# HGRN2 bidirectional mixer: the intra-chunk scores of the two directions are added before one value product, with the forward scores kept in DRAM and the buffers of `Block` rearranged

A Trainium2 kernel in Tile, reviewed for correctness before it was run.

## The reference

~~~python
import jax
import jax.numpy as jnp
from jax import lax
import numpy as np
D_MODEL = 1024
BATCH = 1
SEQ = 2048
DEPTH = 1
GRID_W = 64
CTX_LEN = 256
EPS = 1e-6
HGRN_HEADS = 4
HGRN_DK = 128
HGRN_DV = 128
HGRN_W = HGRN_HEADS * HGRN_DK
HGRN_VW = HGRN_HEADS * HGRN_DV
HGRN_CHUNK = 64
SGU_HEADS = 4
SGU_HEAD_DIM = 128
SGU_W = SGU_HEADS * SGU_HEAD_DIM
SGU_CHUNK = 128
ROWS_PER_CHUNK = SGU_CHUNK // GRID_W
MIX_W = HGRN_VW + SGU_W
IN_W = 3 * HGRN_W + 2 * HGRN_VW + 2 * SGU_W
SPLIT_POINTS = (HGRN_W, 2 * HGRN_W, 3 * HGRN_W, 3 * HGRN_W + HGRN_VW,
                3 * HGRN_W + 2 * HGRN_VW, 3 * HGRN_W + 2 * HGRN_VW + SGU_W)
N_GROUPS = 4
EXPERTS_PER_GROUP = 8
N_EXPERTS = N_GROUPS * EXPERTS_PER_GROUP
TOP_K = 2
D_EXPERT = 512
MOE_BLOCK = 128
kernel_name = 'hybrid_hgrn2_sgu_hmoe_dit'
def rmsnorm(x, gain):
    xf = x.astype(jnp.float32)
    y = xf * lax.rsqrt(jnp.mean(xf * xf, axis=-1, keepdims=True) + EPS)
    return (y * gain.astype(jnp.float32)).astype(x.dtype)
def modulate(h, shift, scale):
    return h * (1 + scale) + shift
def flip(t):
    return jnp.flip(t, axis=1)
def _heads(t, n_heads):
    return t.astype(jnp.float32).reshape(t.shape[0], t.shape[1], n_heads, -1)
def forget_gate(z, lb):
    zf = z.astype(jnp.float32)
    lb = lb.astype(jnp.float32)
    log_f = jnp.logaddexp(jnp.log(lb), jnp.log1p(-lb) + jax.nn.log_sigmoid(zf))
    k = (1.0 - lb) * jax.nn.sigmoid(-zf)
    return log_f, k
def split_mixer_inputs(p, lb):
    q, z_fwd, z_bwd, i, g, u, v = jnp.split(p, SPLIT_POINTS, axis=-1)
    lf_fwd, k_fwd = forget_gate(z_fwd, lb[0])
    lf_bwd, k_bwd = forget_gate(z_bwd, lb[1])
    h = HGRN_HEADS
    return (_heads(q, h), _heads(i, h), _heads(lf_fwd, h), _heads(k_fwd, h),
            _heads(lf_bwd, h), _heads(k_bwd, h), g, u, v)
def hgrn_chunk(q, k, v, log_f, s0):
    b, l = q.shape[0], q.shape[1]
    n = l // HGRN_CHUNK
    def blocks(t):
        return t.reshape(b, n, HGRN_CHUNK, t.shape[2], t.shape[3])
    q, k, v, log_f = blocks(q), blocks(k), blocks(v), blocks(log_f)
    cum = jnp.cumsum(log_f, axis=2)
    ref = cum[:, :, HGRN_CHUNK // 2 - 1][:, :, None]
    tot = cum[:, :, -1]
    scores = jnp.einsum('bnihd,bnjhd->bnhij', q * jnp.exp(cum - ref), k * jnp.exp(ref - cum))
    lower_tri = jnp.tril(jnp.ones((HGRN_CHUNK, HGRN_CHUNK), dtype=bool))
    scores = jnp.where(lower_tri, scores, 0.0)
    o_intra = jnp.einsum('bnhij,bnjhe->bnihe', scores, v)
    u = jnp.einsum('bnjhd,bnjhe->nbhde', k * jnp.exp(tot[:, :, None] - cum), v)
    decay = jnp.exp(tot).transpose(1, 0, 2, 3)
    def step(s, inp):
        d, un = inp
        return d[..., None] * s + un, s
    s_final, s_start = lax.scan(step, s0, (decay, u))
    o_inter = jnp.einsum('bnihd,nbhde->bnihe', q * jnp.exp(cum), s_start)
    return (o_intra + o_inter).reshape(b, l, q.shape[3], v.shape[4]), s_final
def hgrn_final_state(k, v, log_f):
    cum = jnp.cumsum(log_f, axis=1)
    return jnp.einsum('blhd,blhe->bhde', k * jnp.exp(cum[:, -1:] - cum), v)
def hgrn_bidirectional(q, i, lf_f, k_f, lf_b, k_b, s0_f, s0_b):
    o_f, s_f = hgrn_chunk(q, k_f, i, lf_f, s0_f)
    o_b, s_b = hgrn_chunk(flip(q), flip(k_b), flip(i), flip(lf_b), s0_b)
    return o_f + flip(o_b), s_f, s_b
def head_rmsnorm(o, gain):
    o = o * lax.rsqrt(jnp.mean(o * o, axis=-1, keepdims=True) + EPS)
    return o.reshape(o.shape[0], o.shape[1], -1) * gain.astype(jnp.float32)
def spatial_gating(u, v, gain, w_s, b_s, n_chunks):
    b = u.shape[0]
    v = rmsnorm(v, gain).reshape(b, n_chunks, SGU_CHUNK, SGU_HEADS, SGU_HEAD_DIM)
    mixed = jnp.einsum('hij,bnjhd->bnihd', w_s, v) + b_s.T[None, None, :, :, None]
    return u * mixed.reshape(u.shape)
def mixer_output(o, g, u, v, n_chunks, hgrn_gain, sgu_gain, w_s, b_s, w_o):
    hg = (head_rmsnorm(o, hgrn_gain) * jax.nn.silu(g.astype(jnp.float32))).astype(g.dtype)
    sg = spatial_gating(jax.nn.gelu(u), jax.nn.gelu(v), sgu_gain, w_s, b_s, n_chunks)
    return jnp.concatenate([hg, sg], axis=-1) @ w_o
def hier_moe(h, w_group, b_group, w_router, b_router, w_gate, w_up, w_down):
    t, d = h.shape
    logits_g = (h @ w_group).astype(jnp.float32) + b_group.astype(jnp.float32)
    p_group = jax.nn.softmax(logits_g, axis=-1)
    g_sel = jnp.argmax(logits_g, axis=-1)
    p_sel = jnp.take_along_axis(p_group, g_sel[:, None], axis=-1)
    logits_e = ((h @ w_router).astype(jnp.float32) + b_router.astype(jnp.float32))
    logits_e = logits_e.reshape(t, N_GROUPS, EXPERTS_PER_GROUP)
    logits_in = jnp.take_along_axis(logits_e, g_sel[:, None, None], axis=1)[:, 0]
    top_logits, top_idx = lax.top_k(logits_in, TOP_K)
    combine = p_sel * jax.nn.softmax(top_logits, axis=-1)
    expert = (g_sel[:, None] * EXPERTS_PER_GROUP + top_idx).reshape(-1)
    n_slots = t * TOP_K
    order = jnp.argsort(expert)
    e_sorted = expert[order]
    tok_sorted = order // TOP_K
    counts = jax.ops.segment_sum(jnp.ones((n_slots,), jnp.int32), expert, num_segments=N_EXPERTS)
    padded = (counts + MOE_BLOCK - 1) // MOE_BLOCK * MOE_BLOCK
    pad_end = jnp.cumsum(padded)
    pad_start = pad_end - padded
    start = jnp.cumsum(counts) - counts
    dest = pad_start[e_sorted] + jnp.arange(n_slots) - start[e_sorted]
    n_blocks = -(-n_slots // MOE_BLOCK) + N_EXPERTS
    buf = jnp.zeros((n_blocks * MOE_BLOCK, d), h.dtype).at[dest].set(h[tok_sorted])
    block_expert = jnp.minimum(
        jnp.searchsorted(pad_end, jnp.arange(n_blocks) * MOE_BLOCK, side='right'), N_EXPERTS - 1)
    def expert_block(args):
        xb, e = args
        return (jax.nn.silu(xb @ w_gate[e]) * (xb @ w_up[e])) @ w_down[e]
    out = lax.map(expert_block, (buf.reshape(n_blocks, MOE_BLOCK, d), block_expert))
    y_sorted = out.reshape(-1, d)[dest] * combine.reshape(-1)[order][:, None].astype(h.dtype)
    return jax.ops.segment_sum(y_sorted, tok_sorted, num_segments=t)
def setup_inputs(seed: int = 0) -> dict:
    key = jax.random.key(seed)
    ks = jax.random.split(key, 24)
    d = D_MODEL
    def nrm(k, shape, scale):
        return jax.random.normal(k, shape, jnp.float32) * scale
    return {
        'x': nrm(ks[0], (BATCH, SEQ, d), 1.0),
        'c': nrm(ks[1], (BATCH, d), 1.0),
        'ctx': nrm(ks[2], (BATCH, CTX_LEN, d), 1.0),
        'c_ctx': nrm(ks[3], (d,), 1.0),
        'norm1': 1.0 + nrm(ks[4], (DEPTH, d), 0.02),
        'norm2': 1.0 + nrm(ks[5], (DEPTH, d), 0.02),
        'w_mod': nrm(ks[6], (DEPTH, d, 6 * d), 0.5 * d ** -0.5),
        'b_mod': nrm(ks[7], (DEPTH, 6 * d), 0.02),
        'w_in': nrm(ks[8], (DEPTH, d, IN_W), d ** -0.5),
        'lb_logits': nrm(ks[9], (DEPTH, 2, HGRN_W), 0.5),
        'hgrn_norm': 1.0 + nrm(ks[10], (DEPTH, HGRN_VW), 0.02),
        'sgu_norm': 1.0 + nrm(ks[11], (DEPTH, SGU_W), 0.02),
        'sgu_w': nrm(ks[12], (DEPTH, SGU_HEADS, SGU_CHUNK, SGU_CHUNK), SGU_CHUNK ** -0.5),
        'sgu_b': 1.0 + nrm(ks[13], (DEPTH, SGU_HEADS, SGU_CHUNK), 0.02),
        'w_out': nrm(ks[14], (DEPTH, MIX_W, d), MIX_W ** -0.5),
        'w_group': nrm(ks[15], (DEPTH, d, N_GROUPS), d ** -0.5),
        'b_group': nrm(ks[16], (DEPTH, N_GROUPS), 0.01),
        'w_router': nrm(ks[17], (DEPTH, d, N_EXPERTS), d ** -0.5),
        'b_router': nrm(ks[18], (DEPTH, N_EXPERTS), 0.01),
        'w_gate': nrm(ks[19], (DEPTH, N_EXPERTS, d, D_EXPERT), d ** -0.5),
        'w_up': nrm(ks[20], (DEPTH, N_EXPERTS, d, D_EXPERT), d ** -0.5),
        'w_down': nrm(ks[21], (DEPTH, N_EXPERTS, D_EXPERT, d), D_EXPERT ** -0.5),
        'final_norm': 1.0 + nrm(ks[22], (d,), 0.02),
    }
def reference(x, c, ctx, c_ctx, norm1, norm2, w_mod, b_mod, w_in, lb_logits, hgrn_norm,
              sgu_norm, sgu_w, sgu_b, w_out, w_group, b_group, w_router, b_router,
              w_gate, w_up, w_down, final_norm):
    b, l, d = x.shape
    rows = l // GRID_W
    n_lat_chunks = rows // ROWS_PER_CHUNK
    n_ctx_chunks = ctx.shape[1] // SGU_CHUNK
    lb_cum = jnp.cumsum(jax.nn.softmax(lb_logits.astype(jnp.float32), axis=0), axis=0)
    lower_bound = jnp.maximum(lb_cum - lb_cum[0:1], 0.0)
    s_zero = jnp.zeros((b, HGRN_HEADS, HGRN_DK, HGRN_DV), jnp.float32)
    y = ctx
    for layer in range(DEPTH):
        last = layer == DEPTH - 1
        mod_lat = jax.nn.silu(c) @ w_mod[layer] + b_mod[layer]
        mod_ctx = jax.nn.silu(c_ctx) @ w_mod[layer] + b_mod[layer]
        sh1, sc1, g1, sh2, sc2, g2 = jnp.split(mod_lat[:, None, :], 6, axis=-1)
        csh1, csc1, cg1, csh2, csc2, cg2 = jnp.split(mod_ctx[None, None, :], 6, axis=-1)
        p_lat = modulate(rmsnorm(x, norm1[layer]), sh1, sc1) @ w_in[layer]
        p_ctx = modulate(rmsnorm(y, norm1[layer]), csh1, csc1) @ w_in[layer]
        q, i, lf_f, k_f, lf_b, k_b, g, u, v = split_mixer_inputs(p_lat, lower_bound[layer])
        cq, ci, clf_f, ck_f, clf_b, ck_b, cg, cu, cv = split_mixer_inputs(p_ctx, lower_bound[layer])
        if last:
            s_f = hgrn_final_state(ck_f, ci, clf_f)
            s_b = hgrn_final_state(flip(ck_b), flip(ci), flip(clf_b))
        else:
            co, s_f, s_b = hgrn_bidirectional(cq, ci, clf_f, ck_f, clf_b, ck_b, s_zero, s_zero)
            out_ctx = mixer_output(co, cg, cu, cv, n_ctx_chunks, hgrn_norm[layer], sgu_norm[layer],
                                   sgu_w[layer], sgu_b[layer], w_out[layer])
            y = y + cg1 * out_ctx
        lo, _, _ = hgrn_bidirectional(q, i, lf_f, k_f, lf_b, k_b, s_f, s_b)
        out_lat = mixer_output(lo, g, u, v, n_lat_chunks, hgrn_norm[layer], sgu_norm[layer],
                               sgu_w[layer], sgu_b[layer], w_out[layer])
        x = x + g1 * out_lat
        moe_w = (w_group[layer], b_group[layer], w_router[layer], b_router[layer],
                 w_gate[layer], w_up[layer], w_down[layer])
        h2_lat = modulate(rmsnorm(x, norm2[layer]), sh2, sc2).reshape(-1, d)
        if last:
            f_lat = hier_moe(h2_lat, *moe_w).reshape(b, l, d)
        else:
            h2_ctx = modulate(rmsnorm(y, norm2[layer]), csh2, csc2).reshape(-1, d)
            f_all = hier_moe(jnp.concatenate([h2_lat, h2_ctx], axis=0), *moe_w)
            f_lat = f_all[: b * l].reshape(b, l, d)
            y = y + cg2 * f_all[b * l:].reshape(y.shape)
        x = x + g2 * f_lat
    return rmsnorm(x, final_norm)
_first_inputs = setup_inputs
def setup_inputs(seed=0):
    import zlib
    import numpy as np
    out = dict(_first_inputs(seed))
    spreads = {}
    factors = {}
    for name, (base, spread) in spreads.items():
        noise = np.random.default_rng([zlib.crc32(name.encode()), seed]).standard_normal(out[name].shape)
        drawn = base * np.exp(spread * noise) if base else spread * noise
        out[name] = jnp.asarray(drawn.astype(out[name].dtype))
    for name, factor in factors.items():
        out[name] = (out[name] * factor).astype(out[name].dtype)
    return out
_narrow_inputs = setup_inputs
def setup_inputs(seed=0):
    out = dict(_narrow_inputs(seed))
    wider = {'ctx': 12.0,
     'c_ctx': 12.0,
     'norm1': 5.77,
     'norm2': 5.01,
     'hgrn_norm': 12.0,
     'sgu_norm': 11.19,
     'sgu_b': 11.7,
     'b_group': 12.0,
     'b_router': 11.02,
     'final_norm': 3.18}
    for name, times in wider.items():
        mean = out[name].mean()
        out[name] = (mean + times * (out[name] - mean)).astype(out[name].dtype)
    return out
_drawn_inputs = setup_inputs
def setup_inputs(seed=0):
    import zlib
    import numpy as np
    out = dict(_drawn_inputs(seed))
    spreads = {}
    factors = {'ctx': 8.0, 'c_ctx': 8.0, 'b_group': 3.314}
    for name, (base, spread) in spreads.items():
        noise = np.random.default_rng([zlib.crc32(name.encode()), seed]).standard_normal(out[name].shape)
        drawn = base * np.exp(spread * noise) if base else spread * noise
        out[name] = jnp.asarray(drawn.astype(out[name].dtype))
    for name, factor in factors.items():
        out[name] = (out[name] * factor).astype(out[name].dtype)
    return out
~~~

## The kernel before

This version passed the check below.

Parts that the change does not touch are left out, as marked.

~~~python
from contextlib import ExitStack, nullcontext
import concourse.bass as bass
import concourse.tile as tile
from concourse import mybir
from concourse.masks import make_identity
F32 = mybir.dt.float32
F32R = mybir.dt.float32r
BF16 = mybir.dt.bfloat16
I32 = mybir.dt.int32
U8 = mybir.dt.uint8
AF = mybir.ActivationFunctionType
ALU = mybir.AluOpType
AX = mybir.AxisListType
PSUM = bass.MemoryType.PSUM
DRAM = bass.MemoryType.DRAM
P = 128
D = 1024
KD = D // P
T = 2048
NT = T // P
NB = T // 512
TC = 256
W = 512
H = 4
C = 64
NG = 4
NE = 32
EPS = 1e-6
MINB, MAXB, STEP = T * 2 // P, T * 2 // P + NE - 1, 4
NJ = MAXB + 3
EXP_AND_LN = 6
LAG = 2
CQ, CZF, CZB, CI, CG, CU, CV = (512 * n for n in range(7))
def lines(pool, shape, dt=F32, **kw):
# ... lines 35 to 37 left out
    t = pool.tile([shape[0], -(-n // 32) * 32], dt, **kw)[:, :n]
# ... lines 39 to 41 left out
class Mixer:
    def __init__(self, tc, ctx, I, dram):
        self.tc, self.nc, self.I, self.ctx = tc, tc.nc, I, ctx
        self.dram = dram
# ... lines 46 to 63 left out
    def constants(self):
        nc, I = self.nc, self.I
        cp = self.cp = self.ctx.enter_context(self.tc.tile_pool(name="cp", bufs=1))
        self.ident = cp.tile([P, P], F32, name="ident")
        make_identity(nc, self.ident)
        self.ones = cp.tile([P, P], F32, name="ones")
        nc.gpsimd.memset(self.ones, 1.0)
        self.onesr = cp.tile([P, P], F32R, name="onesr")
        nc.vector.tensor_copy(self.onesr, self.ones)
        self.nhalf = cp.tile([P, 1], F32, name="nhalf")
        nc.gpsimd.memset(self.nhalf, -0.5)
        self.epsc = cp.tile([P, 1], F32, name="epsc")
        nc.gpsimd.memset(self.epsc, EPS)
        self.colT = cp.tile([P, 64], F32, name="colT")[:, :44]
        self.silT = cp.tile([P, KD, 2], F32, name="silT")
        self.A1 = cp.tile([P, KD, 2], F32, name="A1")
        self.B1 = cp.tile([P, KD, 2], F32, name="B1")
    def columns(self, mp):
        nc, I = self.nc, self.I
        rows = mp.tile([44, P], F32, name="rows")
# ... lines 84 to 92 left out
    def modulation(self, mp, norm):
        nc, I = self.nc, self.I
        acc = [self.psum("mm") for _ in range(3)]
        last = mp.tile([P, 2, 512], F32, name="last")
        x, up = [], []
        pt = self.psum("t1")
        for k in range(KD):
# ... lines 100 to 103 left out
            w = mp.tile([P, 4, 512], F32, name="wmod", bufs=6)
# ... lines 105 to 119 left out
            for n in range(3):
                if k == KD - 1 and n == 2:
                    for m in range(4):
                        for j in range(2):
                            c = 2 * (12 + m) + j
                            nc.tensor.matmul(pt[:, c : c + 1], last[:, j, m * P : (m + 1) * P], self.ones[:, :1], start=True, stop=True)
                nc.tensor.matmul(acc[n][:2], self.silT[:, k], w[:, n], start=k == 0, stop=k == KD - 1)
        row = mp.tile([2, 1536], F32, name="modrow")
# ... lines 128 to 134 left out
        m = mp.tile([P, 2 * KD, 2], F32, name="modT")
# ... lines 136 to 140 left out
    def psum(self, tag):
        t = self.pp.tile([P, 512], F32, tag=tag, name="ps_" + tag, bufs=self.pbufs[tag])
        return t
    def h_norm(self, pool, src):
        nc = self.nc
        x = pool.tile([P, D], F32, tag="x", name="x", bufs=3)
        nc.sync.dma_start(x, src)
        h = pool.tile([P, KD, P], F32, tag="h", name="h", bufs=3)
# ... lines 149 to 171 left out
    def w_nat(self, pool, c0, pieces=4):
        nc = self.nc
        hi, lo = [], []
        def more():
            g = len(hi)
            st = pool.tile([P, 2, W], F32, tag="wst", name="wst", bufs=2)
            nc.sync.dma_start(st, self.I["w_in"][0, g * 256 : (g + 1) * 256, c0 : c0 + W].rearrange("(k p) n -> p k n", p=P))
            hi.append(pool.tile([P, 2, W], F32R, tag=f"wnh{g}", name="wnh", bufs=1))
            lo.append(pool.tile([P, 2, W], F32R, tag=f"wnl{g}", name="wnl", bufs=1))
# ... lines 181 to 184 left out
    def context(self, xp, cp, np_, prepare):
        nc, I, tc = self.nc, self.I, self.tc
        cth = cp.tile([P, KD, TC], F32R, name="cth")
        ctl = cp.tile([P, KD, TC], F32R, name="ctl")
        tri = cp.tile([P, 2, P], F32, name="tri")
# ... lines 190 to 194 left out
        with tc.tile_pool(name="mod", bufs=1, reuse_waits="tile") as mp:
# ... lines 196 to 208 left out
        def gates(di, wh, wl):
            for t in range(2):
                ps = project(t, wh, wl)
                z = zs[di, t] = cp.tile([P, W], F32, name=f"z{di}{t}")
                nc.vector.tensor_copy(z, ps)
                e = cp.tile([P, W], F32, tag="e", name="e", bufs=1)
# ... lines 215 to 218 left out
                lf = lfs[di, t] = cp.tile([P, W], F32, name=f"lf{di}{t}")
                nc.vector.scalar_tensor_tensor(lf, z, 0.0, e, op0=ALU.min, op1=ALU.subtract)
        def keys(di):
            for t in range(2):
                ps = self.psum("t1")
                other = (t == 0) if di == 0 else (t == 1)
                nc.tensor.matmul(ps, tri[:, di], lfs[di, t], start=True, stop=not other)
                if other:
                    nc.tensor.matmul(ps, self.ones, lfs[di, 1 - t], start=False, stop=True)
                k = zs[di, t]
                nc.vector.tensor_tensor(k, lfs[di, t], k, op=ALU.subtract)
# ... lines 230 to 247 left out
        for t in range(2):
            ps = project(t, wh, wl)
            ic.append(cp.tile([P, W], F32, name=f"ic{t}"))
            nc.scalar.activation(ic[t], ps, AF.Copy)
        return wh, wl, (lambda: keys(1), lambda: state(0), lambda: state(1))
    def context_and_natural(self, hp):
        nc, I, tc = self.nc, self.I, self.tc
        self.hTh, self.hTl = [], []
        def latents(n):
            pool = hp.enter_context(tc.tile_pool(name=f"hp{n}", bufs=1, side="right", reuse_waits="tile"))
            self.hp.append(pool)
            for b in range(2 * n, 2 * n + 2):
                self.hTh.append(pool.tile([P, KD, 512], F32R, tag=f"hTh{b}", name=f"hTh{b}", bufs=1))
                self.hTl.append(pool.tile([P, KD, 512], F32R, tag=f"hTl{b}", name=f"hTl{b}", bufs=1))
        self.hp = []
        with tc.tile_pool(name="nat", bufs=1, reuse_waits="tile") as np_:
            with tc.tile_pool(name="xp", bufs=1, reuse_waits="tile") as xp:
# ... lines 265 to 269 left out
                with ExitStack() as cs:
                    cp = cs.enter_context(tc.tile_pool(name="ctxp", bufs=1, reuse_waits="tile"))
                    wh, wl, rest = self.context(xp, cp, np_, prepare)
                    for t in range(NT):
# ... lines 274 to 276 left out
                        i = xp.tile([P, W], F32, tag="i", name="i", bufs=2)
# ... lines 278 to 288 left out
            with tc.tile_pool(name="vp", bufs=1, reuse_waits="tile") as vp:
                gn = vp.tile([P, W], F32, name="gn")
                nc.sync.dma_start(gn, I["sgu_norm"].to_broadcast([P, W]))
                sb = vp.tile([P, W], F32, name="sb")
                nc.sync.dma_start(sb, I["sgu_b"].rearrange("o h i -> o (h i)").to_broadcast([P, W]))
                ws = vp.tile([P, H, P], F32, name="ws")
                nc.sync.dma_start(ws, I["sgu_w"][0].rearrange("h i j -> i h j"))
                wsT = vp.tile([P, H, P], F32, name="wsT")
# ... lines 297 to 301 left out
                def values(t):
                    ps = self.natural(t, wh, wl)
                    v = vp.tile([P, W], F32, tag="v", name="v", bufs=3)
                    nc.scalar.activation(v, ps, AF.Gelu_apprx_tanh)
                    sq = vp.tile([P, W], F32, tag="sq", name="sq", bufs=1)
# ... lines 307 to 311 left out
                def mixing(t, v):
                    pm = self.psum("t1")
                    for h in range(H):
                        hs = slice(h * P, (h + 1) * P)
                        nc.tensor.matmul(pm[:, hs], v[:, hs], wsT[:, h], start=True, stop=True)
                    m = vp.tile([P, W], F32, tag="m", name="m", bufs=2)
                    nc.vector.tensor_add(m, pm, sb)
                    out = self.mix_d[t // 4][:, :, t % 4 * P : (t % 4 + 1) * P]
                    nc.sync.dma_start(out.rearrange("h d t -> d h t"), m.rearrange("p (h t) -> p h t", h=H))
                before = None
                for t in range(NT):
                    v = values(t)
                    if t % 2:
                        self.split_w_out(vp, t // 2)
                    if before is not None:
                        mixing(t - 1, before)
                    before = v
                wq = self.w_col(CQ, vp, ("wos", "woh", "wol"))
                self.q(0, wq, vp.tile([P, W], F32, tag="v", name="qo", bufs=3))
                mixing(NT - 1, before)
    def natural(self, t, wh, wl):
        b, s = t // 4, slice(t % 4 * P, (t % 4 + 1) * P)
# ... lines 334 to 336 left out
    def w_col(self, c0, pool=None, tags=None):
        nc = self.nc
        if pool:
            st, hi, lo = (pool.tile([P, KD, P], t, tag=n, name="wq", bufs=1) for n, t in zip(tags, (F32, F32R, F32R)))
# ... lines 341 to 343 left out
        st = self.wp.tile([P, KD, P], F32, tag="cst", name="cst", bufs=1)
        nc.sync.dma_start(st, self.I["w_in"][0, :, c0 : c0 + P].rearrange("(k p) n -> p k n", p=P))
        hi = self.wp.tile([P, KD, P], F32R, tag="chi", name="chi", bufs=2)
        lo = self.wp.tile([P, KD, P], F32R, tag="clo", name="clo", bufs=2)
# ... lines 348 to 354 left out
    def q_phase(self):
        nc = self.nc
        with self.tc.tile_pool(name="qp", bufs=2, reuse_waits="tile") as qp:
            late = self.late_modulation(qp)
            for n in range(1, H * NB - LAG):
                for _ in range(3):
                    next(late, None)
# ... lines 362 to 364 left out
    def q(self, n, wq=None, q=None):
        h, b = n // NB, n % NB
        if n == 1 or n and b == 0:
            self.wq = self.w_col(CQ + h * P)
        ps = self.project(wq or self.wq, b)
        if q is None:
            q = self.wp.tile([P, 512], F32, tag="gate", name="qo", bufs=2)
        self.nc.scalar.activation(q, ps, AF.Copy)
        self.nc.sync.dma_start(self.q_d[h][b], q)
    def hgrn(self):
# ... lines 375 to 377 left out
        with tc.tile_pool(name="zc", bufs=1, reuse_waits="tile") as zc, ExitStack() as after:
# ... lines 379 to 381 left out
            zp = after.enter_context(tc.tile_pool(name="zp", bufs=2, reuse_waits="tile"))
            lf = lines(zc, [P, 8, C + 1], name="lf")
            sc = [zc.tile([P, 4, P], F32, name=f"sc{n}") for n in range(2)]
            for n in range(2):
                nc.gpsimd.memset(sc[n], 0.0)
            blocks = []
            for h in range(H):
                for di in range(2):
                    for b in range(NB) if di == 0 else reversed(range(NB)):
                        blocks.append(Block(self, zp, len(blocks), h, di, b, rmask, self.tris[di], lf, sc[len(blocks) % 2]))
            state = None
            for n in range(len(blocks) + 2):
                if n < len(blocks):
                    with tc.issue_after(self.exp_and_ln()) if n == 0 else nullcontext():
                        blocks[n].keys_and_queries()
                if 0 < n <= len(blocks):
                    x = blocks[n - 1]
                    if x.first:
                        state = zp.tile([P, P], F32, name="s0", bufs=2)
                        nc.sync.dma_start(state, self.s0_d[:, x.di, x.h * P : (x.h + 1) * P])
                    state = x.scores_and_states(state)
                if n == len(blocks):
                    self.y[7] = self.mixed(7)
                if n > 1:
                    blocks[n - 2].outputs()
                if n > len(blocks):
                    with tc.issue_after(self.exp_and_ln()):
                        for x in blocks[-2:]:
                            x.norm()
                    self.tail = [i for i in nc.cur_bb.bb.instructions if i.engine == mybir.EngineType.Activation][-1]
                if n < LAG:
                    self.q(H * NB - LAG + n)
                else:
                    self.gate(n - LAG)
                m = n - LAG - len(blocks) + NB
                if m in (0, 2):
                    self.w_out(m // 2)
                if m < 2 and n > 1:
                    blocks[n - 2].norm()
    def exp_and_ln(self):
        nc = self.nc
        ACT = mybir.EngineType.Activation
# ... lines 424 to 427 left out
    def masks(self, pool, masks):
        nc = self.nc
        def new(shape, name, dt=F32):
            return pool.tile(shape, dt, name=name)
# ... lines 432 to 444 left out
        for n in range(2):
            nc.gpsimd.iota(qs[:, n], pattern=[[C, 2], [1, C // 2]], base=n * (C // 2), channel_multiplier=0, allow_small_or_imprecise_dtypes=True)
        one, m = new([P, 2, C], "onem"), new([P, 3, 2, 2, C], "maskf")
        nc.vector.memset(one, 1.0)
# ... lines 449 to 460 left out
    def gate(self, n):
        nc = self.nc
        part, h, b = n // NB % 2, n // (2 * NB), n % NB
        if part:
            b = (3, 1, 2, 0)[b] if h == H - 1 else NB - 1 - b
        if n % NB == 0:
            self.wg = self.w_col((CU, CG)[part] + h * P)
        ps = self.project(self.wg, b)
        a = self.wp.tile([P, 512], F32, tag="gate", name="gate", bufs=2)
        nc.scalar.activation(a, ps, AF.Copy)
        nc.sync.dma_start(self.g_d[b][(1, 0)[part]][h], a)
    def split_w_out(self, pool, k):
        st, hi, lo = (pool.tile([P, D], t, name="wo" + n, bufs=1) for n, t in (("s", F32), ("h", F32R), ("l", F32R)))
# ... lines 474 to 477 left out
    def w_out(self, m):
        b = NB - 1 - m
        hi, lo = (self.hp[1].tile([P, 4, D], F32R, tag=f"hT{x}{b}", name=f"wo{x}{m}", bufs=1) for x in "hl")
        for n, x in enumerate((hi, lo)):
# ... lines 482 to 484 left out
    def mixed(self, m):
        nc = self.nc
        b, s = m // 2, slice(m % 2 * 256, (m % 2 + 1) * 256)
        yz = self.hp[0].tile([P, 2, KD, 256], F32, tag=f"hTh{m % 2}", name="yz", bufs=1)
# ... lines 489 to 496 left out
        yp = self.hp[0].tile([P, 2, KD, 256], F32R, tag=f"hTl{m % 2}", name="yp", bufs=1)
        self.split(yp[:, 0], yp[:, 1], y)
        return yp[:, 0], yp[:, 1]
    def late_modulation(self, lm):
        nc, I = self.nc, self.I
        for n, name in ((2, "g1"), (3, "b2"), (4, "a2"), (5, "g2")):
            acc = lm.tile([P, D], F32, name="acc", bufs=1)
            for k in range(KD):
                w = lm.tile([P, D], F32, name="wm")
# ... lines 506 to 512 left out
            out = lm.tile([1, D], F32, name="row", bufs=1)
            nc.sync.dma_start(out, I["b_mod"][:, n * D : (n + 1) * D])
            for f in range(2):
                s = slice(f * 512, (f + 1) * 512)
                ps = self.psum("t1")
                nc.tensor.matmul(ps[:1], self.ones[:, :1], acc[:, s], start=True, stop=True)
                nc.vector.tensor_add(out[:, s], out[:, s], ps[:1])
            if name == "a2":
                w = lm.tile([1, D], F32, name="n2", bufs=1)
# ... lines 522 to 524 left out
    def row(self, pool, name):
        r = pool.tile([P, D], F32, name="row_" + name, bufs=1)
        self.nc.sync.dma_start(r, self.rows_d[name].to_broadcast([P, D]))
        return r
    def router(self, lg):
        nc, I = self.nc, self.I
        wr = lg.tile([P, KD, NG + NE], F32, name="wr")
        nc.sync.dma_start(wr[:, :, :NG], I["w_group"][0].rearrange("(k p) n -> p k n", p=P))
        nc.sync.dma_start(wr[:, :, NG:], I["w_router"][0].rearrange("(k p) n -> p k n", p=P))
        lb = lg.tile([P, NG + NE], F32, name="lb")
        nc.sync.dma_start(lb[:, :NG], I["b_group"].to_broadcast([P, NG]))
        nc.sync.dma_start(lb[:, NG:], I["b_router"].to_broadcast([P, NE]))
        rows = lg.tile([2 * KD, P], F32, name="ab")
# ... lines 538 to 542 left out
        ab = lg.tile([P, 2 * KD], F32, name="abT")
        nc.vector.tensor_copy(ab, ps[:, : 2 * KD])
        ps, shift = self.psum("t2"), lg.tile([1, NG + NE], F32, name="shift")
# ... lines 546 to 548 left out
        ps = self.psum("t2")
        nc.tensor.matmul(ps[:, : NG + NE], self.ones[:1], shift, start=True, stop=True)
        nc.vector.tensor_add(lb, lb, ps[:, : NG + NE])
        nc.vector.tensor_tensor(wr, wr, ab[:, :KD].unsqueeze(2).to_broadcast([P, KD, NG + NE]), op=ALU.mult)
    def output_projection(self, op, lg):
        nc, I = self.nc, self.I
        wh, wl = zip(*self.wo)
        with self.tc.tile_pool(name="os", bufs=2, reuse_waits="tile") as os_:
# ... lines 557 to 560 left out
            def project(t, y, between, before):
                x = os_.tile([P, D], F32, name="x")
                loads.append(nc.sync.dma_start(x, I["x"][0, t * P : (t + 1) * P]).ins)
                yh, yl = (v[:, :, t % 2 * P : (t % 2 + 1) * P] for v in y)
                h = os_.tile([P, D], F32, name="h", bufs=2)
                if len(rows) == 1:
                    rows.update((n, self.row(os_, n)) for n in ("a2", "b2"))
                st = lines(os_, [P, 3], name="ost")
                fs = [slice(f * 512, (f + 1) * 512) for f in range(2)]
                for f, s in enumerate(fs):
                    ps = self.psum("mm")
                    for k in range(KD):
                        if f == 1 and k in (0, 4):
                            between(k, x)
                        nc.tensor.matmul(ps, yh[:, k], wh[k][:, s], start=k == 0, stop=False)
                        nc.tensor.matmul(ps, yh[:, k], wl[k][:, s], start=False, stop=False)
                        nc.tensor.matmul(ps, yl[:, k], wh[k][:, s], start=False, stop=k == KD - 1)
                    evac.append(nc.vector.tensor_mul(h[:, s], ps, rows["g1"][:, s]).ins)
                    added = nc.vector.tensor_add(x[:, s], x[:, s], h[:, s])
                    nc.scalar.activation(h[:, s], x[:, s], AF.Square, accum_out=st[:, f : f + 1])
                    if f == 0 and before:
                        with self.tc.issue_after(added.ins):
                            before()
                nc.sync.dma_start(self.acc_d[t * P : (t + 1) * P], x)
                nc.vector.tensor_add(st[:, 0:1], st[:, 0:1], st[:, 1:2])
# ... lines 586 to 609 left out
            for m in reversed(range(NT // 2)):
# ... lines 611 to 613 left out
                for t in (2 * m + 1, 2 * m):
                    xT = os_.tile([P, KD, P], F32, name="xT")
# ... lines 616 to 643 left out
    def routing_start(self, rt):
        nc = self.nc
        def new(shape, name, dt=F32, **iota):
            x = rt.tile([P] + list(shape), dt, name=name)
            if iota:
                nc.gpsimd.iota(x, allow_small_or_imprecise_dtypes=True, **iota)
            return x
        R = self.R = {
            "new": new,
            "iota": new([NE], "iota", pattern=[[1, NE]], base=0, channel_multiplier=0),
            "blocks": new([64], "iob", pattern=[[1, 64]], base=0, channel_multiplier=0),
            "rows": new([P], "ior", pattern=[[1, P]], base=0, channel_multiplier=0),
            "tok": new([NT], "tok", pattern=[[P, NT]], base=1, channel_multiplier=1),
            "row": new([1], "row", pattern=[[0, 1]], base=0, channel_multiplier=1),
            "before": new([P], "before"),
            "sums": new([NT + 1, NE], "sums"),
            "pick": new([2, NT, NE], "pick"),
# ... lines 661 to 663 left out
        }
        nc.gpsimd.memset(R["before"], 1.0)
        nc.gpsimd.affine_select(out=R["before"], in_=R["before"], compare_op=ALU.is_gt, fill=0.0, base=0, pattern=[[1, P]], channel_multiplier=-1)
        nc.vector.memset(R["sums"][:, NT], 0.0)
        R["turn"] = rt.tile([1, NJ], F32, name="turn")
        nc.gpsimd.iota(R["turn"], pattern=[[1, NJ]], base=0, channel_multiplier=0, allow_small_or_imprecise_dtypes=True)
        e, odd, R["by"], R["after"] = (new([NE + 1], n) for n in ("e_", "odd", "by", "after"))
        oi = new([NE + 1], "oi", I32)
# ... lines 672 to 685 left out
    def choose(self, L, t0, tn, tp):
        nc, R = self.nc, self.R
        ts = slice(t0, t0 + tn)
        def new(shape, name, dt=F32):
            return tp.tile([P] + list(shape), dt, name=name, bufs=1)
# ... lines 691 to 744 left out
    def routing(self, rt, rv):
# ... lines 746 to 779 left out
        some = rt.tile([1, NJ], I32, name="some")
        blk, late = R["blk"], new([2, NT], "late")
        pl = self.psum("t0")
        for t in reversed(range(0, NT, 4)):
            ts = slice(t, t + 4)
            b, l = blk[:, :, ts], late[:, :, ts]
            tmp = rv.tile([P, 2, 4, NE], F32, name="starts", bufs=2)
# ... lines 787 to 791 left out
            v = rv.tile([P, 2, 2, 4, 64], F32, tag="xT", name="v", bufs=2)
# ... lines 793 to 807 left out
    def experts(self, mp, sp, pp):
        nc, tc, I = self.nc, self.tc, self.I
        S = self.tab
        xg = [mp.tile([P, D], F32, name=f"xg{n}") for n in range(2)]
        for x in xg:
            nc.gpsimd.memset(x, 0.0)
        acts = [mp.tile([P, 512], F32, name=f"a{n}") for n in range(2)]
        rows = [[sp.tile([P, KD, P], F32R, name=f"x{x}{n}") for x in "hl"] for n in range(2)]
        parts = [[[sp.tile([P, 2, D], F32R, name=f"w{x}{s}{n}") for n in range(2)] for s in range(2)] for x in "hl"]
        g2 = self.row(sp, "g2")
        stage = [[[sp.tile([P, 2, D], F32, name=f"st{s}{part}{n}") for n in range(2)] for part in range(3)] for s in range(2)]
        SP = mybir.EngineType.SP
        pin = tc.keep_in_program_order
        self.last = None
        def load(j, part):
            here = any(i is self.last for i in nc.cur_bb.bb.instructions)
            with tc.issue_after(self.last) if here else nullcontext():
# ... lines 825 to 827 left out
                for n, st in enumerate(stage[j % 2][part]):
# ... lines 829 to 831 left out
                    if (j, part, n) == (1, 1, 1):
                        tc.add_manual_dep(dma.ins, self.got.name, mybir.DependencyInfo(mybir.DependencyClass.Sync, mybir.DependencyReason.DATA), reason="rows first")
# ... lines 834 to 842 left out
        def high(j, part, n):
            at = place.setdefault((j, part), len(place) % 2)
            pin(nc.scalar.activation(parts[0][at][n], stage[j % 2][part][n], AF.Copy))
        def low(j, part, n, end=None):
# ... lines 847 to 854 left out
        def fetch(j):
            if j <= MAXB:
                rows = bass.IndirectOffsetOnAxis(ap=S["index"][:, j : j + 1], axis=0)
                dma = nc.gpsimd.indirect_dma_start(xg[j % 2], None, self.h_d[:, :], rows, bounds_check=T - 1, oob_is_err=False)
                self.got = dma.ins
        def turn(x, tag, hi, lo):
            n = x.shape[1] // P
            ps = pp.tile([P, n, P], F32, name=tag, bufs=1)
# ... lines 863 to 867 left out
        def turn_act(a):
            act = [mp.tile([P, 4, P], F32R, tag="a" + x, name="a" + x, bufs=2) for x in "hl"]
            turn(a, "turn_a", *act)
            return act
        def bank():
            return pp.tile([P, 512], F32, name="bank", bufs=3)
# ... lines 874 to 884 left out
        def collect(j, ps, y=None):
            y = mp.tile([P, D], F32, tag="y", name="y", bufs=1) if y is None else y
            pin(nc.vector.scalar_tensor_tensor(y, ps.rearrange("p f n -> p (f n)"), S["weight"][:, j : j + 1], g2, op0=ALU.mult, op1=ALU.mult))
            rows = bass.IndirectOffsetOnAxis(ap=S["index"][:, j : j + 1], axis=0)
            nc.gpsimd.indirect_dma_start(self.acc_d[:, :], rows, y, None, bounds_check=T - 1, oob_is_err=False, compute_op=ALU.add)
        def sums():
            return pp.tile([P, 2, 512], F32, name="sums", bufs=1)
        def steps(js, end=None):
            for j in js:
# ... lines 894 to 898 left out
                if j:
# ... lines 900 to 903 left out
                    low(j - 1, 2, 1, end)
                if end is not None:
                    yield
                product(j, 0, range(4, KD), pg)
# ... lines 908 to 912 left out
                low(j, 1, 1, end)
                if end is not None:
                    yield
                if not j:
                    pin(nc.scalar.activation(a, pg, AF.Silu))
                    turn_rows(j + 1)
# ... lines 919 to 945 left out
        def finish(j):
# ... lines 947 to 962 left out
            def begin(x, then):
                rstd = mp.tile([P, 3], F32, tag="rstd", name="rstd", bufs=9)
# ... lines 965 to 980 left out
            ixf = mp.tile([P, 3], F32, name="ixf", bufs=1)
# ... lines 982 to 994 left out
            others = bank()
            pin(nc.tensor.matmul(others[:, : 2 * P], self.ones, diag, start=True, stop=True))
            for t in range(6):
                begin(xs[t], store(t))
# ... lines 999 to 1006 left out
            seen = mp.tile([P, 2], F32, name="seen", bufs=1)
# ... lines 1008 to 1011 left out
            once = mp.tile([P, 2], I32, name="once", bufs=1)
# ... lines 1013 to 1016 left out
            for n in range(3):
                pin(nc.gpsimd.indirect_dma_start(again[n], None, self.acc_d[:, :], rows_of(index[:, n : n + 1]), bounds_check=T - 1, oob_is_err=False))
            for t in range(13, NT):
                norm(xs[t], store(t))
            replaced = []
            def replace(n):
                def then(x):
                    ix = index[:, 2:] if n == 2 else once[:, n : n + 1]
                    dma = pin(nc.gpsimd.indirect_dma_start(self.out[0], rows_of(ix), x, None, bounds_check=T - 1, oob_is_err=False)).ins
                    for i in stores:
                        tc.add_manual_dep(dma, i.name, mybir.DependencyInfo(mybir.DependencyClass.Sync, mybir.DependencyReason.DATA), reason="all rows first")
# ... lines 1028 to 1064 left out
class Block:
    def __init__(self, mx, zp, n, h, di, b, rmask, tri, lf, sc):
        self.mx, self.nc, self.zp, self.h, self.di, self.b = mx, mx.nc, zp, h, di, b
        self.rmask, self.tri, self.lf, self.sc = rmask, tri, lf, sc
        self.first = n % NB == 0
        self.clear = n % NB < 2
        self.order = range(8) if di == 0 else range(7, -1, -1)
    def keys_and_queries(self):
        nc, mx, zp, h, b, lf = self.nc, self.mx, self.zp, self.h, self.b, self.lf
        fwd = self.di == 0
        if self.first and (h or self.di):
            mx.wz = mx.w_col((CZF, CZB)[self.di] + h * P)
        q = zp.tile([P, 512], F32, tag="q", name="q", bufs=1)
        nc.sync.dma_start(q, mx.q_d[h][b])
        z = mx.project(mx.wz, b)
        z3 = z.rearrange("p (c t) -> p c t", t=C)
        if fwd:
            inc, exc, tot, turned = slice(1, C + 1), slice(0, C), C, slice(None)
        else:
            inc, exc, tot, turned = slice(0, C), slice(1, C + 1), 0, slice(None, None, -1)
        mid = C // 2
        if self.first:
            nc.vector.memset(lf[:, :, C - tot : C - tot + 1], 0.0)
        a = zp.tile([P, 512], F32, name="a", bufs=1)
# ... lines 1089 to 1091 left out
        nc.vector.scalar_tensor_tensor(lf[:, :, inc], z3, 0.0, a.rearrange("p (c t) -> p c t", t=C), op0=ALU.min, op1=ALU.subtract)
        cum = lines(zp, [P, 8, C + 1], name="cum", bufs=1)
        cumf, maskf, lff = (t.rearrange("p c t -> p (c t)") for t in (cum, self.rmask, lf))
        nc.vector.tensor_tensor_scan(cumf[:, turned], maskf, lff[:, turned], 0.0, op0=ALU.mult, op1=ALU.add)
        r = lines(zp, [P, 8, C + 1], name="r", bufs=1)
        nc.vector.tensor_tensor(r, cum, cum[:, :, mid : mid + 1].to_broadcast([P, 8, C + 1]), op=ALU.subtract)
        g = lines(zp, [P, 3, 8], name="g", bufs=2)
        nc.vector.tensor_copy(g[:, 0], cum[:, :, mid])
        nc.vector.tensor_copy(g[:, 1], r[:, :, tot])
        nc.vector.tensor_copy(g[:, 2], cum[:, :, tot])
        nc.scalar.activation(g, g, AF.Exp)
        A, B = (0, 1) if fwd else (1, 0)
        pick = lambda x, c: x.rearrange("p (j c) -> p j c", c=2)[:, :, c]
        wide = lambda x, c: pick(x, c).unsqueeze(2).to_broadcast([P, 4, C])
        both = self.both = lines(zp, [P, 4], name="both")
        nc.vector.tensor_mul(both, pick(g[:, 2], A), pick(g[:, 2], B))
        qx = self.qx = zp.tile([P, 512], F32, name="qx")
        kx = self.kx = zp.tile([P, 512], F32, name="kx")
        kp = self.kp = zp.tile([P, 512], F32, name="kp", bufs=1)
        qp = self.qp = zp.tile([P, 512], F32, name="qp", bufs=3)
        ka = self.ka = zp.tile([P, 4, C], F32, name="ka", bufs=1)
        qb = self.qb = zp.tile([P, 4, C], F32, name="qb", bufs=1)
# ... lines 1114 to 1116 left out
        m = zp.tile([P, 8, C], F32, tag="a", name="km", bufs=1)
# ... lines 1118 to 1124 left out
        ke = self.ke = zp.tile([P, 256], F32, name="ke", bufs=1)
        for o in range(2):
            n = o if fwd else 1 - o
            src = kx.rearrange("p (a o h t) -> p a o h t", a=2, o=2, h=2)[:, :, n, :, o * (C // 2) : (o + 1) * (C // 2)]
            nc.vector.tensor_copy(ke.rearrange("p (a h o t) -> p a h o t", a=2, h=2, o=2)[:, :, :, o], src)
        nc.vector.tensor_tensor(self.keys(kp, B), self.keys(kx, B), fours(wide(g[:, 1], B)), op=ALU.mult)
        kf = fours(ka) if fwd else fours(ka)[:, :, ::-1]
        nc.vector.tensor_tensor(kf, self.keys(kx, A), fours(wide(g[:, 1], A)), op=ALU.mult)
        nc.vector.tensor_tensor(self.keys(kp, A), kf, fours(wide(g[:, 2], B)), op=ALU.mult)
        nc.vector.tensor_mul(qx, qx, q)
        qp3 = qp.rearrange("p (c t) -> p c t", t=C)
        nc.vector.tensor_tensor(qb, chunk(qx3, B), wide(g[:, 0], B), op=ALU.mult)
        nc.vector.tensor_tensor(chunk(qp3, A), chunk(qx3, A), wide(g[:, 0], A), op=ALU.mult)
# ... lines 1138 to 1140 left out
    def scores_and_states(self, state):
        nc, mx, zp, h, b, sc, tri = self.nc, self.mx, self.zp, self.h, self.b, self.sc, self.tri
        qx, kx, kp = self.qx, self.kx, self.kp
        fwd = self.di == 0
        iv = self.iv = zp.tile([P, 4, P], F32, name="iv")
        nc.sync.dma_start(iv, mx.i_d[b][:, :, h * P : (h + 1) * P].rearrange("j t e -> t j e"))
        if self.clear:
            nc.gpsimd.memset(sc, 0.0)
        hf = C // 2
        late, early = (hf, 0) if fwd else (0, hf)
        psc, pso = mx.psum("t0"), mx.psum("t0")
        qh = qx.rearrange("p (c t) -> p c t", t=C)
        for j in range(4):
            nc.tensor.matmul(psc[:, j * C : (j + 1) * C], kx[:, j * P : (j + 1) * P], qh[:, 2 * j : 2 * j + 2, late : late + hf], start=True, stop=True)
        for a in range(2):
            s = slice(256 + a * P, 256 + (a + 1) * P)
            nc.tensor.matmul(psc[:, s], self.ke[:, s.start - 256 : s.stop - 256], qh[:, 4 * a : 4 * a + 4, early : early + hf], start=True, stop=True)
        f = lambda x: x.rearrange("p j t -> p (j t)")
        for a in range(2):
            s = slice(a * P, (a + 1) * P)
            nc.tensor.matmul(pso[:, s], f(self.ka)[:, s], f(self.qb)[:, s], start=True, stop=True)
        pk = mx.psum("t1")
        for j in range(4):
            s = slice(j * P, (j + 1) * P)
            nc.tensor.transpose(pk[:, s], kp[:, s], mx.ident)
        kt = zp.tile([P, 4, P], F32, tag="kt", name="kt", bufs=1)
        nc.scalar.activation(kt.rearrange("p j d -> p (j d)"), pk, AF.Copy)
        sch = sc.rearrange("p j (c t) -> p (j c) t", c=2)
        half = lambda x, n: x[:, n * 256 : (n + 1) * 256].rearrange("p (c t) -> p c t", t=hf)
        for n, at in enumerate((late, early)):
            nc.vector.copy_predicated(sch[:, :, at : at + hf], half(tri, n), half(psc, n))
        part = lambda x: x.rearrange("p (j t) -> p j t", t=C)
        nc.vector.copy_predicated(sc[:, :, C:] if fwd else sc[:, :, :C], part(tri[:, 512:]), part(pso[:, :256]))
        pu = mx.psum("t1")
        for j in range(4):
            nc.tensor.matmul(pu[:, j * P : (j + 1) * P], kt[:, j], iv[:, j], start=True, stop=True)
        self.states = {}
        for j in range(4) if fwd else reversed(range(4)):
            self.states[j] = state
            new = zp.tile([P, P], F32, name="state", bufs=9)
            nc.vector.scalar_tensor_tensor(new, state, self.both[:, j : j + 1], pu[:, j * P : (j + 1) * P], op0=ALU.mult, op1=ALU.add)
            state = new
        return state
    def outputs(self):
        nc, mx, zp, h, b = self.nc, self.mx, self.zp, self.h, self.b
        fwd = self.di == 0
        o = self.o = zp.tile([P, 512], F32, name="o")
        if not fwd:
            nc.sync.dma_start(o, mx.o_d[h][b])
        po = mx.psum("t2")
        for j in range(4):
            s = slice(j * P, (j + 1) * P)
            nc.tensor.matmul(po[:, s], self.states[j], self.qp[:, s], start=True, stop=False)
            nc.tensor.matmul(po[:, s], self.iv[:, j], self.sc[:, j], start=False, stop=True)
        if fwd:
            nc.scalar.activation(o, po, AF.Copy)
            nc.sync.dma_start(mx.o_d[h][b], o)
            return
        nc.vector.tensor_add(o, o, po)
    def norm(self):
        if self.di == 0:
            return
        nc, mx, zp, h, b, o = self.nc, self.mx, self.zp, self.h, self.b, self.o
        sq = zp.tile([P, 512], F32, tag="a", name="sq", bufs=1)
        nc.scalar.activation(sq, o, AF.Square)
        sh, sl = (zp.tile([P, 512], F32R, tag=t, name="sq" + t, bufs=1) for t in ("q", "kt"))
        mx.split(sh, sl, sq)
        pn = mx.psum("t2")
        nc.tensor.matmul(pn, mx.onesr, sh, start=True, stop=False)
        nc.tensor.matmul(pn, mx.onesr, sl, start=False, stop=True)
        nc.scalar.activation(sq, pn, AF.Ln, scale=1.0 / P, bias=mx.epsc)
        nc.scalar.activation(sq, sq, AF.Exp, scale=-0.5)
        nc.vector.scalar_tensor_tensor(o, o, mx.colT[:, 24 + h : 25 + h], sq, op0=ALU.mult, op1=ALU.mult)
        (nc.gpsimd if h == H - 1 else nc.sync).dma_start(mx.n_d[b][h], o)
def layer(tc, ctx, I, out=None):
    nc = tc.nc
    dram = ctx.enter_context(tc.tile_pool(name="dram", bufs=1, space=DRAM))
    M = Mixer(tc, ctx, I, dram)
    M.out = out
    M.i_d = [dram.tile([4, P, W], F32, name=f"i_d{b}") for b in range(NB)]
    M.mix_d = [dram.tile([H, P, 512], F32, name=f"mix_d{b}") for b in range(NB)]
    M.q_d, M.o_d = ([[dram.tile([P, 512], F32, name=f"{n}_d{h}{b}") for b in range(NB)] for h in range(H)] for n in "qo")
    M.n_d = [dram.tile([H, P, 512], F32, name=f"n_d{b}") for b in range(NB)]
    M.wo_d = [[dram.tile([4, P, D], F32, name=f"wo{x}_d{m}") for m in range(2)] for x in "hl"]
    M.g_d = [[dram.tile([H, P, 512], F32, name=f"{n}_d{b}") for n in "gu"] for b in range(NB)]
    M.h_d = dram.tile([T, D], F32, name="h_d")
    M.acc_d = dram.tile([T, D], F32, name="acc_d")
    M.rows_d = {n: dram.tile([1, D], F32, name=n + "_d") for n in ("g1", "a2", "b2", "g2")}
    M.constants()
    edge = ctx.enter_context(tc.tile_pool(name="edge", bufs=1, side="right"))
    edge.tile([P, 24], F32, name="edge")
    M.s0_d = dram.tile([P, 2, W], F32, name="s0_d")
    M.pbufs = {"mm": 3, "t0": 2, "t1": 2, "t2": 1}
    left = ExitStack()
    def pool(name, **kw):
        return tc.tile_pool(name=name, reuse_waits="tile", **kw)
    with tc.tile_pool(name="pp", bufs=1, space=PSUM) as pp:
        M.pp = pp
        hp = ExitStack()
        with pool("ms", bufs=1) as ms:
            M.tris = [ms.tile([P, 3 * 4 * C], U8, name=f"masks{di}") for di in range(2)]
# ... lines 1242 to 1247 left out
        M.tab = {
            "index": tab.tile([P, 64], I32, name="index"), "weight": tab.tile([P, 64], F32, name="weight"),
            "expert": tab.tile([1, NJ], I32, name="expert"), "fresh": tab.tile([1, NJ], I32, name="fresh"), "count": tab.tile([1, 16], I32, name="count")[:, :1],
        }
        with pool("lg", bufs=1, side="right") as lg:
            L = lg.tile([P, NT, NG + NE], F32, name="L")
# ... lines 1254 to 1258 left out
_INS = ['x', 'c', 'ctx', 'c_ctx', 'norm1', 'norm2', 'w_mod', 'b_mod', 'w_in', 'lb_logits', 'hgrn_norm', 'sgu_norm',
        'sgu_w', 'sgu_b', 'w_out', 'w_group', 'b_group', 'w_router', 'b_router', 'w_gate', 'w_up', 'w_down', 'final_norm']
_OUT = (1, T, D)
def kernel(**inputs):
    import numpy as np
    import concourse.bacc as bacc
    from concourse.bass_utils import run_bass_kernel_spmd
    nc = bacc.Bacc("TRN2", target_bir_lowering=False, num_devices=1)
    arrays, aps = {}, {}
    for name in _INS:
        a = np.ascontiguousarray(inputs[name])
        arrays["in_" + name] = a
        aps[name] = nc.dram_tensor("in_" + name, a.shape, mybir.dt.from_np(a.dtype), kind="ExternalInput").ap()
    out = nc.dram_tensor("out", _OUT, F32, kind="ExternalOutput").ap()
# ... lines 1273 to 1277 left out
~~~

## The change

Both directions multiply their masked score tile by the same values `iv`, so the two products can become one: (forward scores + backward scores) times values. A forward block now stores its `sc` in `sc_d[h][b]` and leaves out the value matmuls. The backward block of the same head and position loads that tile, adds its own `sc`, and runs the four matmuls once. The new `scf` tile is given room in SBUF by keeping `o` in one buffer instead of two.

~~~diff
--- before.py
+++ after.py
@@ -392,9 +392,11 @@
             state = None
             for n in range(len(blocks) + 2):
                 if n < len(blocks):
                     with tc.issue_after(self.exp_and_ln()) if n == 0 else nullcontext():
-                        blocks[n].keys_and_queries()
+                        blocks[n].keys_and_queries(blocks[n - 2] if n > 1 else None)
+                elif n > 1:
+                    blocks[n - 2].both_scores()
                 if 0 < n <= len(blocks):
                     x = blocks[n - 1]
                     if x.first:
                         state = zp.tile([P, P], F32, name="s0", bufs=2)
@@ -412,8 +414,10 @@
                 if n < LAG:
                     self.q(H * NB - LAG + n)
                 else:
                     self.gate(n - LAG)
+                if 0 < n <= len(blocks):
+                    blocks[n - 1].forward_scores()
                 m = n - LAG - len(blocks) + NB
                 if m in (0, 2):
                     self.w_out(m // 2)
                 if m < 2 and n > 1:
@@ -1068,16 +1072,18 @@
         self.rmask, self.tri, self.lf, self.sc = rmask, tri, lf, sc
         self.first = n % NB == 0
         self.clear = n % NB < 2
         self.order = range(8) if di == 0 else range(7, -1, -1)
-    def keys_and_queries(self):
+    def keys_and_queries(self, before):
         nc, mx, zp, h, b, lf = self.nc, self.mx, self.zp, self.h, self.b, self.lf
         fwd = self.di == 0
         if self.first and (h or self.di):
             mx.wz = mx.w_col((CZF, CZB)[self.di] + h * P)
         q = zp.tile([P, 512], F32, tag="q", name="q", bufs=1)
         nc.sync.dma_start(q, mx.q_d[h][b])
         z = mx.project(mx.wz, b)
+        if before:
+            before.both_scores()
         z3 = z.rearrange("p (c t) -> p c t", t=C)
         if fwd:
             inc, exc, tot, turned = slice(1, C + 1), slice(0, C), C, slice(None)
         else:
@@ -1180,19 +1186,31 @@
             new = zp.tile([P, P], F32, name="state", bufs=9)
             nc.vector.scalar_tensor_tensor(new, state, self.both[:, j : j + 1], pu[:, j * P : (j + 1) * P], op0=ALU.mult, op1=ALU.add)
             state = new
         return state
+    def forward_scores(self):
+        nc, mx, sc = self.nc, self.mx, self.sc
+        there = mx.sc_d[self.h][self.b]
+        if self.di == 0:
+            nc.sync.dma_start(there, sc)
+            return
+        self.scores = self.zp.tile([P, 4, P], F32, name="scf", bufs=1)
+        nc.sync.dma_start(self.scores, there)
+    def both_scores(self):
+        if self.di:
+            self.nc.vector.tensor_add(self.scores, self.scores, self.sc)
     def outputs(self):
         nc, mx, zp, h, b = self.nc, self.mx, self.zp, self.h, self.b
         fwd = self.di == 0
-        o = self.o = zp.tile([P, 512], F32, name="o")
+        o = self.o = zp.tile([P, 512], F32, name="o", bufs=1)
         if not fwd:
             nc.sync.dma_start(o, mx.o_d[h][b])
         po = mx.psum("t2")
         for j in range(4):
             s = slice(j * P, (j + 1) * P)
-            nc.tensor.matmul(po[:, s], self.states[j], self.qp[:, s], start=True, stop=False)
-            nc.tensor.matmul(po[:, s], self.iv[:, j], self.sc[:, j], start=False, stop=True)
+            nc.tensor.matmul(po[:, s], self.states[j], self.qp[:, s], start=True, stop=fwd)
+            if not fwd:
+                nc.tensor.matmul(po[:, s], self.iv[:, j], self.scores[:, j], start=False, stop=True)
         if fwd:
             nc.scalar.activation(o, po, AF.Copy)
             nc.sync.dma_start(mx.o_d[h][b], o)
             return
@@ -1219,8 +1237,9 @@
     M.out = out
     M.i_d = [dram.tile([4, P, W], F32, name=f"i_d{b}") for b in range(NB)]
     M.mix_d = [dram.tile([H, P, 512], F32, name=f"mix_d{b}") for b in range(NB)]
     M.q_d, M.o_d = ([[dram.tile([P, 512], F32, name=f"{n}_d{h}{b}") for b in range(NB)] for h in range(H)] for n in "qo")
+    M.sc_d = [[dram.tile([P, 4, P], F32, name=f"sc_d{h}{b}") for b in range(NB)] for h in range(H)]
     M.n_d = [dram.tile([H, P, 512], F32, name=f"n_d{b}") for b in range(NB)]
     M.wo_d = [[dram.tile([4, P, D], F32, name=f"wo{x}_d{m}") for m in range(2)] for x in "hl"]
     M.g_d = [[dram.tile([H, P, 512], F32, name=f"{n}_d{b}") for n in "gu"] for b in range(NB)]
     M.h_d = dram.tile([T, D], F32, name="h_d")
~~~

## The check

The check is the build for the chip, then a run in the instruction-level simulator with its race detector on. The run must end, and the outputs must be finite and agree with the reference within bounds. The ways it can end:

A. it passes
B. a data race: two accesses to the same memory (SBUF, PSUM or DRAM) that nothing orders, a PSUM bank conflict among them
C. a semaphore race: a wait that different increments can meet, or an increment or clear that is not ordered with a wait and can change what the wait sees
D. deadlock or hang: instructions wait on each other for ever, whether the build finds the cycle, the simulator stops, or the run times out
E. NaN or inf turns up in an output or on the way
F. wrong values: finite, but they differ from the reference by more than the check allows
G. a read of memory that was never written or still holds another tile's data, or an access out of bounds
H. the build refuses the kernel: no space, an operand or instruction that the hardware rules do not allow, or a check of the builder such as low-precision accumulation
I. the chip stops the program with an error

## The review, before the run

**Algebra and layout.** `sc` has key tokens on partitions, pair `j` next, and query tokens on columns. Both directions multiply it by `iv`, loaded in the same order from `i_d[b]`, into the same columns of `po`. Adding the two tiles is therefore valid, and the diagonal is rightly counted once per direction. The extra fp32 add is harmless.

**DRAM round trip.** Forward block 8h+b writes `sc_d[h][b]`, and backward block 8h+7-b reads it. The closest pair is blocks 8h+3 and 8h+4, with the write in trip 8h+4 and the read in trip 8h+5. These are `dram` tiles with distinct names, tracked like `o_d`. Safe.

**`sc` reuse.** Block n-2 uses `sc[n % 2]`. It is filled in trip n-1 and read by `both_scores` in trip n. It is overwritten by `scores_and_states` of block n in trip n+1, where `clear` also zeroes it at each change of direction. The forward store is read before that overwrite too. Safe, and no element is unwritten.

**`scf`, one buffer.** Trip n runs `both_scores(n-2)`, then `outputs(n-2)`, then `forward_scores(n-1)`. The old tile's last reader precedes the new tile's first write in code. The tail is covered: trips 32 and 33 take the `elif`, and `forward_scores` of block 31 runs in trip 32. Safe.

**PSUM groups.** A forward `po` slice is now one matmul with `stop=fwd`. A backward slice is still start then stop before the next slice begins. Safe.

**Space.** `scf` adds 2 KiB per partition, and `o` going from two buffers to one returns 2 KiB.

**`o` with `bufs=1`.** This is the place that deserves the least trust. In most trips `norm()` of block n-2 runs in the same trip as its `outputs()`, so `o` is free before the next block wants it. That holds only while `m < 2`. Here `m = n - LAG - len(blocks) + NB = n - 2 - 32 + 4 = n - 30`, so the in-trip norm stops after n = 31.

In trip 32 `outputs()` of block 30 fills its `o`, and no norm follows. In trip 33 `outputs()` of block 31 comes first. Only then does `for x in blocks[-2:]: x.norm()` run, for blocks 30 and 31, both backward. Two `o` tiles must therefore be live at once, as the old default of two buffers in `zp` allowed.

Reordering could save this only if `norm(30)` could finish before block 31 loads `o`. PSUM tag `t2` rules that out, because `M.pbufs` gives it one bank and the four tags already fill all eight banks:

- The load `nc.sync.dma_start(o, mx.o_d[h][b])` of block 31 needs the only `o` slot, so it waits for the last access to block 30's `o`: the final multiply and store in `norm(30)`.
- `norm(30)` needs `pn = mx.psum("t2")`. Block 31's `po = mx.psum("t2")` is first written earlier in code, so `pn` queues behind it.
- Block 31's `po` is released only after `nc.vector.tensor_add(o, o, po)`, which needs block 31's `o` loaded.

That closes a cycle: `o31` load → `norm(30)` → `pn` → release of `po31` → add into `o31` → `o31` load. The matmuls into `po31` themselves need only `states`, `qp`, `iv` and `scores`, all available. So `po31` takes the bank and holds it. The scheduler should find no ready work for these slots and report a deadlock at build.

The remaining doubt is code left out of the listing that might change `pbufs`. With all eight banks assigned, that looks unlikely.

Chances: A 7%, B 1%, C 1%, D 86%, E 0.5%, F 1.5%, G 1%, H 1.5%, I 0.5%.

Forecast: D

## The result

The version deadlocked.

~~~text
DeadlockException: Deadlock detected!
Tile o_7825 (needed by I-7826, InstDMACopy from kernel.py::1206) is waiting for a slot of tag 'o' (without tag= or offset=, a tile's tag is its name) of pool 'zp' (bufs=1); all of that tag's slots are held by o_7772.
Tile ps_mm_8047 (needed by I-8073, InstMatmult from kernel.py::579) is waiting for a slot of tag 'mm' of pool 'pp' (bufs=3); all of that tag's slots are held by ps_mm_7931, ps_mm_7959, ps_mm_8014.
Tile ps_t2_7844 (needed by I-7845, InstMatmult from kernel.py::1227) is waiting for a slot of tag 't2' of pool 'pp' (bufs=1); all of that tag's slots are held by ps_t2_7827.
If the tiles on a line above must be live at the same time, raise bufs= for their tag or give some of them another tag.
  line 1292, in kernel: with tile.TileContext(nc) as tc, ExitStack() as ctx:
~~~

## The repair

A later version passed the same check. Against the failing version:

~~~diff
--- before.py
+++ after.py
@@ -1064,19 +1064,19 @@
                 run(steps(range(j, j + STEP)))
                 rest(j + STEP)
             with more.Else():
                 finish(j)
         rest(MINB - 2)
 class Block:
     def __init__(self, mx, zp, n, h, di, b, rmask, tri, lf, sc):
         self.mx, self.nc, self.zp, self.h, self.di, self.b = mx, mx.nc, zp, h, di, b
         self.rmask, self.tri, self.lf, self.sc = rmask, tri, lf, sc
-        self.first = n % NB == 0
+        self.first, self.last = n % NB == 0, n == 2 * H * NB - 1
         self.clear = n % NB < 2
         self.order = range(8) if di == 0 else range(7, -1, -1)
     def keys_and_queries(self, before):
         nc, mx, zp, h, b, lf = self.nc, self.mx, self.zp, self.h, self.b, self.lf
         fwd = self.di == 0
         if self.first and (h or self.di):
             mx.wz = mx.w_col((CZF, CZB)[self.di] + h * P)
         q = zp.tile([P, 512], F32, tag="q", name="q", bufs=1)
         nc.sync.dma_start(q, mx.q_d[h][b])
@@ -1195,19 +1195,19 @@
             return
         self.scores = self.zp.tile([P, 4, P], F32, name="scf", bufs=1)
         nc.sync.dma_start(self.scores, there)
     def both_scores(self):
         if self.di:
             self.nc.vector.tensor_add(self.scores, self.scores, self.sc)
     def outputs(self):
         nc, mx, zp, h, b = self.nc, self.mx, self.zp, self.h, self.b
         fwd = self.di == 0
-        o = self.o = zp.tile([P, 512], F32, name="o", bufs=1)
+        o = self.o = zp.tile([P, 512], F32, tag="kx", name="o") if self.last else zp.tile([P, 512], F32, name="o", bufs=1)
         if not fwd:
             nc.sync.dma_start(o, mx.o_d[h][b])
         po = mx.psum("t2")
         for j in range(4):
             s = slice(j * P, (j + 1) * P)
             nc.tensor.matmul(po[:, s], self.states[j], self.qp[:, s], start=True, stop=fwd)
             if not fwd:
                 nc.tensor.matmul(po[:, s], self.iv[:, j], self.scores[:, j], start=False, stop=True)
         if fwd:
~~~

## Which parts matter

Each of these was run through the same check:

- only the part of the repair at lines 1073 to 1073 (from `self.first = n % NB == 0`) of the failing version: deadlocked, as before

## Why

**The lines.** `outputs()` now asks for `o = self.o = zp.tile([P, 512], F32, name="o", bufs=1)`. Before, `o` took the default of `tc.tile_pool(name="zp", bufs=2, ...)`. The tail of `hgrn()` still needs two `o` tiles alive at once.

**Where the overlap lies.** `len(blocks)` is 32, so n runs from 0 to 33. The ordinary call, `if m < 2 and n > 1: blocks[n - 2].norm()`, has m = n - 30, so it last runs at n = 31, for block 29. Trip 32 runs `outputs()` of block 30 with no norm. Trip 33 runs `outputs()` of block 31, and only then `for x in blocks[-2:]: x.norm()`, block 30 first.

**Tying the message to this trip.** Line 1206 is the load of `o` in `outputs()`, and line 1227 is the first matmul of `norm()`. After o_7825 come the load (7826), `po` (7827), eight matmuls (7828 to 7835) and the add (7836), if numbers are handed out consecutively. Seven numbers are left before ps_t2_7844. In any earlier trip with a norm, `gate()` stands in between. Its psum tile, at least one matmul, tile, activation and DMA, with at least five items of `norm()` before `pn`, make ten. Only the tail of trip 33 fits. So o_7825 and ps_t2_7827 are block 31's `o` and `po`, ps_t2_7844 is block 30's `pn`, and o_7772, the previous `o`, is block 30's.

**The cycle, in code order:**

1. o_7772 (block 30) holds the only `o` slot.
2. o_7825 (block 31) comes later and waits for that slot. Its release needs the final multiply and store of block 30's `norm()`, which stand later still.
3. ps_t2_7827 comes after o_7825. Its matmuls do not need `o`, so it takes the single `t2` bank. It is released only after `nc.vector.tensor_add(o, o, po)`, which needs o_7825 loaded.
4. ps_t2_7844 comes last and waits for ps_t2_7827. Block 30's `norm()` cannot finish without it, so o_7772 is never released.

The `mm` line is not needed for this. Line 579 is the first matmul of `output_projection`. Its tile and its three holders have higher numbers than the tiles of the cycle, and nothing in the cycle uses `mm`. Why those three banks are held is not settled by the lines printed.

**The repair.** Line 1204 gives the last block's `o` the tag `kx`, which has the two default slots of `zp` and the same shape. Block 30's `kx` is last used in `scores_and_states` at n = 31, so its slot is free by trip 33. No later block asks for `kx`. Block 31's `o` therefore loads without waiting for block 30's, the add runs, `t2` is released, and both norms follow. This is a cure: the two live tiles now have two slots, at no extra SBUF.

Line 1073 defines `self.last` (n == 31), which line 1204 reads. Alone it deadlocked as before, so it is only a support. Line 1204 alone was not run; without 1073 the attribute would not exist.

The `sc_d` tiles, `scf`, `both_scores`, `forward_scores` and `stop=fwd` are no part of the fault. They stand unchanged in the version that passed. Going back to `bufs=2` for `o` should also break the cycle (not run). Whether 2 KiB more per partition would fit beside `scf` is not shown.

## On a chip

No program reached a chip: the build raised `DeadlockException` while assigning slots, so the tool's message is the whole harm shown. The circular need is real and not a quirk of the checker: in the order of the code, two `o` tiles must live on one slot, and block 30's `pn` stands behind block 31's `po` on the one `t2` bank. If the same reuse of both slots, in the same order, were coded by hand as semaphore waits, the engines would wait for ever, and the Trainium skill's "Debugging Trainium Hangs" lists unsatisfiable waits among the causes of a hang (not run).

## The review in hindsight

The review was right in letter and cause. The deciding step was working out `m = n - 30` and seeing that "In trip 32 `outputs()` of block 30 fills its `o`, and no norm follows", so the two last blocks' `o` tiles overlap on one slot.

A single slot with overlapping tiles could still have been saved by letting `norm(30)` run early. The review closed that escape with the one `t2` bank: `po` of block 31 stands before `pn` in code, takes the bank, and is released only by an add that needs block 31's `o`. The first and third of the message's lines that begin with "Tile" are these two waits.

Its doubt about left-out code changing `pbufs` is answered by the message, which prints `t2` with bufs=1. It did not mention the `mm` wait in `output_projection`, which lies later in code and is not needed for the cycle. Its findings that the sum of scores, the DRAM round trip, `sc` reuse and the space were safe agree with the repaired version, which keeps that code and passed.

## What to carry to other kernels

When a change lowers `bufs` for a tag, check the first and last trips of a software-pipelined loop as well as the steady state, because a tail that batches the last uses can keep two tiles alive. Write down, in code order, the first write of the new tile and the last use of the old one. If the last use comes later, see whether it needs another scarce slot, such as a one-bank PSUM tag, that the new tile's work already holds. A tag of the same shape whose tiles are dead by then can supply the missing slot, as `kx` did here.
